# A change to a kernel

A Trainium2 kernel in raw Bass for eight cores. Each change is traced through the code before it is run; then its result is given, and at the end why.

## The inputs

From the reference program:

~~~python
D_MODEL = 1024
BATCH = 4
SEQ = 4096
DEPTH = 1
PLE_DIM = 256
HEAD_DIM = 64
DILATED_CFG = ((128, 1), (512, 4), (2048, 16))
N_GROUPS = 3
HEADS_PER_GROUP = 8
ATT_HEADS = N_GROUPS * HEADS_PER_GROUP
ATT_QKV = ATT_HEADS * HEAD_DIM
ATT_OUT = HEADS_PER_GROUP * HEAD_DIM
ROT_DIM = HEAD_DIM // 4
ROPE_THETA = 500000.0
GLA_HEADS = 4
GLA_DK = 128
GLA_DV = 256
GLA_KEY = GLA_HEADS * GLA_DK
GLA_VAL = GLA_HEADS * GLA_DV
GLA_GATE_RANK = 16
GLA_TAU = 16.0
GLA_CHUNK = 64
EPS = 1e-6
IN_SPLITS = (ATT_QKV, ATT_QKV, ATT_QKV, ATT_OUT,
             GLA_KEY, GLA_KEY, GLA_VAL, GLA_GATE_RANK, GLA_VAL,
             D_MODEL, D_MODEL)
IN_COLS = sum(IN_SPLITS)
def setup_inputs(seed: int = 0) -> dict:
    key = jax.random.key(seed)
    ks = jax.random.split(key, 18)
    f32 = jnp.float32
    def nrm(k, shape, fan_in):
        return jax.random.normal(k, shape, f32) * (fan_in ** -0.5)
    def gain(k, shape):
        return 1.0 + 0.1 * jax.random.normal(k, shape, f32)
    return {
        "x": jax.random.normal(ks[0], (BATCH, SEQ, D_MODEL), f32),
        "p": jax.random.normal(ks[1], (DEPTH, BATCH, SEQ, PLE_DIM), f32),
        "positions": jnp.broadcast_to(jnp.arange(SEQ, dtype=jnp.int32), (BATCH, SEQ)),
        "norm_g": gain(ks[2], (DEPTH, D_MODEL)),
        "w_in": nrm(ks[3], (DEPTH, D_MODEL, IN_COLS), D_MODEL),
        "qk_norm_q": gain(ks[4], (DEPTH, HEAD_DIM)),
        "qk_norm_k": gain(ks[5], (DEPTH, HEAD_DIM)),
        "gla_gate_w2": nrm(ks[6], (DEPTH, GLA_GATE_RANK, GLA_KEY), GLA_GATE_RANK),
        "gla_gate_b": 0.1 * jax.random.normal(ks[7], (DEPTH, GLA_KEY), f32),
        "gla_norm_g": gain(ks[8], (DEPTH, GLA_DV)),
        "w_att_proj": nrm(ks[9], (DEPTH, ATT_OUT, D_MODEL), ATT_OUT),
        "w_gla_proj": nrm(ks[10], (DEPTH, GLA_VAL, D_MODEL), GLA_VAL),
        "w_out": nrm(ks[11], (DEPTH, D_MODEL, D_MODEL), D_MODEL),
        "ple_norm_g": gain(ks[12], (DEPTH, D_MODEL)),
        "w_ple_gate": nrm(ks[13], (DEPTH, D_MODEL, D_MODEL), D_MODEL),
        "w_ple": nrm(ks[14], (DEPTH, PLE_DIM, D_MODEL), PLE_DIM),
    }
~~~

## The kernel

This version passes the check below. Parts that the changes do not touch are left out, as marked.

~~~python
import numpy as np
import ml_dtypes
import concourse.bass as bass
import concourse.mybir as mybir
from concourse.bass_utils import run_bass_kernel_spmd
F32 = mybir.dt.float32
BF16 = mybir.dt.bfloat16
I32 = mybir.dt.int32
AF = mybir.ActivationFunctionType
ALU = mybir.AluOpType
AX = mybir.AxisListType
NPBF = ml_dtypes.bfloat16
D = 1024
T = 2048
NT = T // 128
# ... lines 16 to 41 left out
        self.J = B - 16 // d
# ... lines 43 to 88 left out
class Memory:
    def __init__(self, nc):
# ... lines 91 to 94 left out
        self.banks = [nc.alloc_psum_tensor("bank%d" % i, [128, 512], F32).ap() for i in range(8)]
        self.bankb = [b.bitcast(BF16) for b in self.banks]
    def dram(self, nc):
        def din(name, shape, dt):
            return nc.dram_tensor(name, list(shape), dt, kind="ExternalInput").ap()
# ... lines 100 to 121 left out
        self.scru = nc.dram_tensor("scru", [T, D], BF16, kind="Internal").ap()
        self.scr = {4: nc.dram_tensor("scr4", [T, 520], BF16, kind="Internal").ap(),
                    16: nc.dram_tensor("scr16", [T, 520], BF16, kind="Internal").ap()}
# ... lines 125 to 136 left out
        self.ident = self.cbf[:, 0:128]
# ... lines 138 to 153 left out
        self.pTb = [self.alloc("pTb", [128, T], BF16)]
# ... lines 155 to 188 left out
    def sbuf_gla(self, tables, base):
# ... lines 190 to 193 left out
        self.ktT = [second[:, 8192 + k * 512:8192 + (k + 1) * 512] for k in range(8)]
# ... lines 195 to 202 left out
        self.ek = self.ring("ek", 2, [128, 512], F32)
        self.glr = self.alloc("glr", [128, 512], BF16)
        self.w2s = self.alloc("w2s", [128, 512], BF16)
        self.ktk4 = self.ring("ktk", 2, [128, 4, 4, 128], BF16)
# ... lines 207 to 209 left out
        qt = self.alloc("qtT", [128, 8, 4, 128], BF16)
        self.qtT = [qt[:, k] for k in range(8)]
        self.xn = [qt[:, 2 * k:2 * k + 2].rearrange("p a i t -> p (a i t)") for k in (2, 3)]
        late = self.alloc("late", [128, 2, 1024], BF16)
        self.U = self.alloc("U", [128, 4, 256], F32)
        vg = self.alloc("vg", [128, 2, 1024], BF16)
        am = self.alloc("am", [128, 2, 512], BF16)
        ubst = self.alloc("ubst", [128, 2, 8, 128], BF16)
        ubb = self.alloc("ubb", [128, 2, 1024], BF16)
        self.dec = self.alloc("dec", [128, 4, 16], F32)
        self.ss1 = self.alloc("ssx", [128, 32], F32)
        self.nr = self.ring("nr", 5, [128, 4], F32)
        self.ss3 = self.alloc("ss", [128, 4], F32)
        self.Sb = [late[:, k] for k in range(2)]
        self.vg = [vg[:, k] for k in range(2)]
# ... lines 225 to 231 stand in the diff
        self.kd = [[k[:, i] for i in range(4)] for k in self.kd4]
        self.xt += [ubst.rearrange("p a c t -> p (a c t)").bitcast(F32), self.U.rearrange("p h e -> p (h e)")]
# ... lines 234 to 251 left out
        self.ubT = self.hTh.rearrange("p c t -> p (c t)").rearrange("p (j c t) -> p j c t", c=8, t=128)
        self.top = base
        self.wfc = self.ring("wfc", 3, [128, 28, 128], BF16)
        self.sg = self.ring("sg", 2, [128, 512], F32)
# ... lines 256 to 268 left out
    def sbuf_final(self, base, limit):
        first = self.hTo.rearrange("p c t -> p (c t)").bitcast(F32)
        second = self.hTh.rearrange("p c t -> p (c t)").bitcast(F32)
        self.x1 = [(first if J < 8 else second)[:, (J % 8) * 1024:(J % 8 + 1) * 1024] for J in range(NT)]
# ... lines 273 to 275 left out
        self.xnT = [(third if J < 8 else fourth)[:, (J % 8) * 1024:(J % 8 + 1) * 1024].rearrange("p (c t) -> p c t", t=128)
                    for J in range(NT)]
        self.o5 = self.ring("of", 2, [128, D], F32)
        self.xn5 = self.ring("xm", 2, [128, D], BF16)
# ... lines 280 to 284 left out
        self.ss5 = self.alloc("ss", [128, NT], F32)
        self.sg5 = self.xt5[0:2]
# ... lines 287 to 290 left out
SIGNALS = (
    "cbf_in", "ngb_in", "w2_in", "const_b", "pos_in", "x_in0", "x_in1", "x_in2", "x_in3", "wgl_in", "wk_in0", "wk_in1", "wq_in", "wv_in", "w1_in", "w2_in0", "w2_in1", "w2_in2",
    "x_sq", "x_ln", "x_rs", "xn", "x_tr", "hT",
    "posf", "ang", "angstep", "angle", "table",
    "v_one", "k_mm", "v_mm", "q_mm", "k_free", "v_free", "q_free", "sqk", "sqq", "ssq", "lnv", "rs", "rt1", "rt2",
# ... lines 296 to 307 stand in the diff
    sp_attention(nc, m, s)
    sp_final(nc, m, s)
def sp_gla(nc, m, s):
    sp = nc.sync
    def x_load(t):
        j = X_ORDER[t]
        if t >= 4:
            sp.wait_ge(s["xn"], t - 3)
        sp.dma_start(out=m.xt[t % 4], in_=m.xs[j * 128:(j + 1) * 128, :]).then_inc(s["x_in%d" % (t % 4)], 16)
    for dst, src in ((m.w2rep, m.w2_d), (m.parts, m.parts_d), (m.gbT, m.gb_d)):
        sp.dma_start(out=dst, in_=src).then_inc(s["w2_in"], 16)
    x_load(0)
    x_load(1)
    sp.dma_start(out=m.cbf, in_=m.cbf_d).then_inc(s["cbf_in"], 16)
    sp.dma_start(out=m.ngb, in_=m.ng_d).then_inc(s["ngb_in"], 16)
    x_load(2)
    x_load(3)
    sp.wait_ge(s["wk_in0"], 32)
    for t in range(4, 8):
        x_load(t)
    for dst, src in ((m.trif, m.trif_d), (m.gqb, m.gq_d), (m.gkb, m.gk_d), (m.gqk, m.gqk_d), (m.gnb, m.gn_d)):
# ... lines 329 to 334 stand in the diff
    sp.dma_start(out=m.invt, in_=m.invf).then_inc(s["pos_in"], 16)
def sp_attention(nc, m, s):
    sp = nc.sync
    last = GRP[2][0]
    for i, a, b, c, e in iterations():
        if b is not None and b.d == 1 and not b.halo:
            if b.J == 0:
                for k in range(3):
                    sp.wait_ge(s["st_out%d" % k], 16 * len(range(k, 32, 3)))
            if b.J >= 3:
                sp.wait_ge(s["pv"], 4 * (32 + b.J - 3) + 4)
            for nat, dd in ((m.nat4, 4), (m.nat16, 16)):
                sp.dma_start(out=nat[b.J % 3].rearrange("p b e -> p (b e)"),
                             in_=m.scr[dd][b.J * 128:(b.J + 1) * 128, :]).then_inc(s["nat_in%d" % (b.J % 3)], 16)
        if a is not None and a.d == 1 and not a.halo:
            if a.J == 0:
                sp.wait_ge(s["k_mm"], last.n + 1)
# ... lines 352 to 359 stand in the diff
            row0 = (512 * c.J + c.r) if c.d == 4 else c.r
            sp.dma_start(out=m.scr[c.d][row0:row0 + 127 * c.d + 1:c.d, :],
                         in_=m.ost[c.m % 3].rearrange("p b e -> p (b e)")).then_inc(s["st_out%d" % (c.m % 3)], 16)
FC_PART = ((4, 0), (8, 4), (8, 12), (8, 20))
def sp_final(nc, m, s):
# ... lines 365 to 374 stand in the diff
    pe_z(nc, m, s)
    pe_merge(nc, m, s)
    pe_final(nc, m, s)
def hT_wait(eng, s, n):
    eng.wait_ge(s["hT"], n)
def attn_project(nc, m, s, b, tile, col, done):
    pe = nc.tensor
    W = m.wbuf[b.gidx % 2][:, :, col:col + 512]
# ... lines 383 to 385 left out
    for c in range(8):
        mm = pe.matmul(m.banks[tile % 3], lhsT=m.hsrc(b.L0, 128, b.d, c), rhs=W[:, c, :], start=(c == 0), stop=(c == 7))
    mm.then_inc(s[done], 1)
def pe_attention(nc, m, s):
    pe = nc.tensor
    def transposes(b):
        pvw = m.bankb[3].rearrange("p (w c t) -> p w c t", w=2, t=128)
        if b.n >= 1:
            pe.wait_ge(s["kT"], b.n)
        if b.m >= 1:
            pe.wait_ge(s["qT"], b.m)
        if b.d == 1 and b.J >= 3:
            pe.wait_ge(s["ua"], b.J - 2)
        pe.wait_ge(s["rot"], b.n + 1)
        for w in range(1 if b.halo else 2):
            flat = m.kqn[b.n % 3][:, w].rearrange("p h e -> p (h e)")
            for c in range(4):
                t = pe.transpose(out=pvw[:, w, c, :], in_=flat[:, c * 128:(c + 1) * 128], identity=m.ident)
        t.then_inc(s["tr"], 1)
    def out_transposes(e):
        pvt = m.bankb[3][:, 0:512].rearrange("p (c t) -> p c t", t=128)
        flat = m.uab[e.J % 2].rearrange("p h e -> p (h e)")
        pe.wait_ge(s["uab"], 2 * e.J + 2)
        last = GRP[2][min(e.J + 3, 16)]
        pe.wait_ge(s["kT"], last.n + 1)
        pe.wait_ge(s["qT"], last.m + 1)
        if e.J >= 1:
            pe.wait_ge(s["ua"], e.J)
        for k in range(4):
            t = pe.transpose(out=pvt[:, k, :], in_=flat[:, k * 128:(k + 1) * 128], identity=m.ident)
        t.then_inc(s["ua_tr"], 1)
    def scores(b, st):
# ... lines 418 to 428 left out
        for pi in range(2):
            hp = 2 * st + pi
            for kk, kt in ((0, pkT), (1, kT)):
# ... lines 432 to 435 left out
                mm = pe.matmul(yb[:, reg], lhsT=kt[64:128, hp, :], rhs=qT[64:128, hp, :], start=False, stop=end,
                               skip_group_check=True)
        mm.then_inc(s["scores"], 1)
    def others(b, st):
        J = b.J
# ... lines 441 to 446 left out
        pe.matmul(out, lhsT=m.ident, rhs=m.nat4[J % 3][:, st, :], start=True, stop=False, skip_group_check=True)
        pe.matmul(out, lhsT=m.ident, rhs=m.nat16[J % 3][:, st, :], start=False, stop=False, skip_group_check=True)
    def pv(b, st, which):
        e = 4 * b.m + 2 * st + which
        V, pV, PT = m.V[b.n % 7], m.V[(b.n - 1) % 7], m.PT[e % 4]
        bank = m.banks[6 + st]
# ... lines 453 to 457 left out
        for pi in range(2):
            h = 2 * (2 * st + pi) + which
            reg = bank[:, (h % 4) * 65:(h % 4) * 65 + 65]
            pe.matmul(reg, lhsT=PT[:, (2 * pi) * 128:(2 * pi + 1) * 128], rhs=pV[:, h, :], start=(b.d != 1), stop=False,
                      skip_group_check=True)
# ... lines 463 to 479 stand in the diff
        if i in GROUP_START[1:3]:
            pe.wait_ge(s["w2_in%d" % (GROUP_START.index(i) - 1)], 96)
# ... lines 482 to 487 left out
        if e is not None:
            out_transposes(e)
# ... lines 490 to 497 left out
        if c is not None:
            if c.d == 1:
                others(c, 1)
            pv(c, 1, 0)
# ... lines 502 to 509 stand in the diff
                pe.wait_ge(s["k_free"], NB)
                pe.wait_ge(s["v_free"], NB)
# ... lines 512 to 516 left out
def unit_tile(u):
    return (u // 4) % 2 * 4 + u % 4
def pe_gla(nc, m, s):
    pe = nc.tensor
    pe.wait_ge(s["cbf_in"], 16)
    def x_transposes(t):
        pe.wait_ge(s["xn"], t + 1)
        if t >= 26:
            pe.wait_ge(s["hT"], t)
        elif t >= 2:
            pe.wait_ge(s["hT"], t - 1)
        pv = m.bankb[x_bank(t)].rearrange("p (c t) -> p c t", t=128)
        for c in range(8):
            x = pe.transpose(out=pv[:, c, :], in_=m.xn_of(t)[:, c * 128:(c + 1) * 128], identity=m.ident)
        x.then_inc(s["x_tr"], 1)
    def gate_rows(g, bank):
        if g >= 6:
            pe.wait_ge(s["ktT"], 4 * g)
        hT_wait(pe, s, min(4 * g + 4, 32))
        hs = unit_tokens(m, 4 * g)
        for c in range(8):
            mm = pe.matmul(bank, lhsT=m.Wglr[:, c, :], rhs=hs[c], start=(c == 0), stop=(c == 7))
        mm.then_inc(s["glr_ps"], 1)
    def logits(u):
# ... lines 541 to 544 left out
        if u >= 21:
            pe.wait_ge(s["qtT"], u - 16)
        pe.matmul(m.banks[0], lhsT=m.w2s[:, h * 128:(h + 1) * 128], rhs=m.glr, start=True, stop=True).then_inc(
            s["lgt_ps"], 1)
    def k_proj(u):
        h = u % 4
        bank = m.banks[(1, 3)[u % 2] if u < 16 else 1]
# ... lines 552 to 561 left out
        for c in range(8):
            mm = pe.matmul(bank, lhsT=m.Wkg[:, c, h * 128:(h + 1) * 128], rhs=hs[c], start=(c == 0), stop=(c == 7))
        mm.then_inc(s["k_ps"], 1)
    def q_proj(u):
        h = u % 4
        bank = m.banks[3 if u < 20 else 0]
        if 17 <= u < 20:
            pe.wait_ge(s["qtT"], u - 16)
        if u == 16:
            pe.wait_ge(s["ktT"], 16)
# ... lines 572 to 574 left out
        hs = unit_tokens(m, u)
        for c in range(8):
# ... lines 577 to 591 stand in the diff
        t.then_inc(s["kt_ps"], 1)
    def halo_rows(c):
        if c == 0:
            pe.wait_ge(s["ktk"], 16)
            pe.wait_ge(s["hT"], 26)
        if c >= 2:
            pe.wait_ge(s["gt"], c - 1)
        for k in range(16):
            it, i = 3 - k // 4, k % 4
            mm = pe.matmul(m.banks[6 + c % 2], lhsT=m.xg[k][:, c * 128:(c + 1) * 128], rhs=m.kd[it][i],
                           start=(k == 0), stop=(k == 15))
        mm.then_inc(s["gt_ps"], 1)
    def halo_state(c):
        pe.wait_ge(s["gt"], c + 1)
# ... lines 606 to 608 left out
        for h in range(4):
            mm = pe.matmul(m.banks[4 + h // 2][:, (h % 2) * 256:(h % 2 + 1) * 256], lhsT=m.GT[c % 2][:, h * 128:(h + 1) * 128],
# ... lines 611 to 613 left out
    def values(j):
        for half in range(2):
# ... lines 616 to 620 left out
            for c in range(8):
                mm = pe.matmul(m.banks[3 + half], lhsT=m.hTo[:, c, j * 128:(j + 1) * 128],
                               rhs=m.Wvg[:, c, half * 512:(half + 1) * 512], start=(c == 0), stop=(c == 7))
            mm.then_inc(s["v_ps"], 1)
    def inner(j):
        n, i = j // 4, j % 4
        pe.wait_ge(s["qtT"], 4 * n + 4)
        pe.wait_ge(s["ktT"], 16 + 4 * n + 4)
        if j == 0:
            pe.wait_ge(s["sb0"], 2)
        else:
            pe.wait_ge(s["am"], j)
        for h in range(4):
            u = 16 + 4 * n + h
            mm = pe.matmul(m.banks[5][:, h * 128:(h + 1) * 128], lhsT=m.ktT[unit_tile(u)][:, i * 128:(i + 1) * 128],
                           rhs=m.qtT[unit_tile(u)][:, i, :], start=True, stop=True)
# ... lines 637 to 643 stand in the diff
                h = 2 * hp + hh
                mm = pe.matmul(m.banks[3 + hp][:, hh * 256:(hh + 1) * 256], lhsT=m.ktk[4 * (n % 2) + i][:, h, :],
                               rhs=m.vg[j % 2][:, h * 256:(h + 1) * 256], start=True, stop=True)
            mm.then_inc(s["kv_ps"], 1)
    def outputs(j):
        n, i = j // 4, j % 4
        pe.wait_ge(s["am"], j + 1)
        pe.wait_ge(s["vg"], 2 * j + 2)
        for hp in range(2):
            if j == 0:
                pe.wait_ge(s["gt"], 8)
            else:
                pe.wait_ge(s["ubb"], 4 * (j - 1) + 2 * hp + 2)
            for hh in range(2):
# ... lines 658 to 660 left out
                if j >= 1:
                    pe.wait_ge(s["Sb"], 4 * (j - 1) + h + 1)
                pe.matmul(reg, lhsT=m.qtT[unit_tile(u)][:, i, :], rhs=m.Sb[(j + 1) % 2][:, h * 256:(h + 1) * 256],
                          start=True, stop=False)
# ... lines 665 to 682 stand in the diff
    gate_rows(0, m.banks[4])
    k_proj(0)
    pe.wait_ge(s["w2part"], 7)
    logits(0)
    for u in range(16):
# ... lines 688 to 694 left out
        if u >= 1:
            k_transposes(u - 1)
        for t in X_STEPS[1 + u]:
            x_transposes(t)
    for x in range(4):
# ... lines 700 to 702 left out
        if x == 0:
            k_proj(u)
            k_transposes(15)
# ... lines 706 to 712 stand in the diff
            halo_state(2 * x - 1)
        halo_rows(2 * x + 1)
        if X_STEPS[17 + x]:
            x_transposes(X_STEPS[17 + x][1])
# ... lines 717 to 735 stand in the diff
            k_proj(u)
        if j == 12:
            pe.wait_ge(s["w1_in"], 96)
            pe.wait_ge(s["qtT"], 16)
            pe.wait_ge(s["ef"], 32)
            attn_project(nc, m, s, ALLB[0], ALLB[0].kt, 512, "k_mm")
        if j == 14:
            pe.wait_ge(s["ktT"], 32)
            attn_project(nc, m, s, ALLB[0], ALLB[0].vt, 1024, "v_mm")
# ... lines 745 to 757 stand in the diff
    tg, which, fc = Z_TILES[k]
    W = m.Wzg if which == "g" else m.Wza
    if k >= 8:
        pe.wait_ge(s["sz"], k - 7)
    for c in range(8):
        mm = pe.matmul(m.banks[k % 8], lhsT=W[:, c, fc * 128:(fc + 1) * 128],
                       rhs=m.hTo[:, c, tg * 512:(tg + 1) * 512], start=(c == 0), stop=(c == 7))
    mm.then_inc(s["z_ps"], 1)
# ... lines 766 to 772 left out
def pe_merge(nc, m, s):
    pe = nc.tensor
    for it in range(32):
# ... lines 776 to 783 left out
        B = [m.banks[(4 * it + k) % 8] for k in range(4)]
        for p, (poff, nk, goff) in enumerate(((0, 4, 4), (12, 8, 20))):
# ... lines 786 to 798 left out
            for c in range(8):
                mm = pe.matmul(B[2 * p + 1], lhsT=wt[:, goff + c, :], rhs=m.hTo[:, c, tok], start=(c == 0), stop=(c == 7))
            mm.then_inc(s["y_ps"], 1)
def pe_final(nc, m, s):
# ... lines 803 to 805 left out
    pe.wait_ge(s["sg"], 62)
    def out_proj(J):
        if J % 4 == 0:
            pe.wait_ge(s["yT"], 29 + J // 4)
        for half in range(2):
            if J >= 2:
                pe.wait_ge(s["x1"], 2 * (J - 2) + half + 1)
            for c in range(8):
# ... lines 814 to 855 stand in the diff
def act_program(nc, m, s):
    act_gla(nc, m, s)
# ... lines 858 to 863 left out
def act_turns(nc, m, s, lo, hi):
# ... lines 865 to 872 left out
    for i, a, b, c, e in iterations():
        if not lo <= i < hi:
            continue
        if i == 0:
            act.wait_ge(s["kv_ps"], 30)
            act.wait_ge(s["qtT"], 16)
# ... lines 879 to 885 stand in the diff
        if own_before is not None:
            inverse_root(own_before.n + own_before.m + 1)
# ... lines 888 to 920 left out
def act_gla(nc, m, s):
# ... lines 922 to 933 left out
        for k, dst in enumerate((m.sinT, m.cosT)):
# ... lines 935 to 940 left out
    def gate(u):
        ef = m.ef[u % 2]
        act.wait_ge(s["lgt_ps"], u + 1)
        if u >= 2:
            act.wait_ge(s["ek"], u - 1)
        if u >= 18:
            act.wait_ge(s["qtT"], u - 17)
            act.wait_ge(s["dec"], u - 17)
        if u == 0:
            act.wait_ge(s["negb"], 1)
        act.activation(out=ef, in_=m.banks[0], func=AF.Exp, scale=-1.0, bias=m.negb[:, u % 4:u % 4 + 1]).then_inc(s["ef"], 1)
        act.wait_ge(s["ef"], u + 1)
        act.activation(out=ef, in_=ef, func=AF.Ln, bias=1.0).then_inc(s["sp"], 1)
# ... lines 954 to 975 left out
    def values(j):
        for half in range(2):
# ... lines 978 to 981 left out
            act.activation(out=m.vg[j % 2][:, half * 512:(half + 1) * 512], in_=m.banks[3 + half], func=AF.Copy).then_inc(
                s["vg"], 1)
    def states(j):
        for h in range(4):
            act.wait_ge(s["U"], 4 * j + h + 1)
            act.wait_ge(s["dec"], 4 * (j // 4) + h + 1)
            if j >= 1:
                act.wait_ge(s["o_ps"], 2 * (j - 1) + h // 2 + 1)
            act.activation(out=m.Sb[j % 2][:, h * 256:(h + 1) * 256], in_=m.U[:, h, :], func=AF.Copy,
                           scale=m.dec[:, h, j:j + 1]).then_inc(s["Sb"], 1)
    def norms(j):
        for h in range(4):
            act.wait_ge(s["o_ps"], 2 * j + h // 2 + 1)
            if h == 0 and j >= 1:
                act.wait_ge(s["ubb"], 4 * j)
# ... lines 997 to 1003 stand in the diff
        act.activation(out=m.ss3, in_=m.ss3, func=AF.Ln, scale=1.0 / 256, bias=EPS).then_inc(s["oln"], 1)
        act.wait_ge(s["oln"], j + 1)
        act.activation(out=m.ss3, in_=m.ss3, func=AF.Exp, scale=-0.5).then_inc(s["ors"], 1)
# ... lines 1007 to 1009 left out
    gate(0)
    stats(4)
    stats(5)
    for u in range(16):
        decays(u)
        gate(u + 1)
# ... lines 1016 to 1028 left out
    for half in range(2):
# ... lines 1030 to 1055 left out
def act_merge(nc, m, s):
# ... lines 1057 to 1059 left out
    for it in range(32):
        for p in range(2):
# ... lines 1062 to 1064 left out
            act.activation(out=m.sg[p], in_=m.banks[(4 * it + 2 * p + 1) % 8], func=AF.Sigmoid).then_inc(s["sg"], 1)
def act_final(nc, m, s):
# ... lines 1067 to 1069 left out
    def stats(J):
        col = m.ss5[:, J:J + 1]
        act.wait_ge(s["x1"], 2 * J + 2)
        if J >= 1:
            act.wait_ge(s["f_sq"], J)
# ... lines 1075 to 1100 stand in the diff
    dve_attention(nc, m, s)
    dve_z(nc, m, s)
    dve_merge(nc, m, s)
    dve_final(nc, m, s)
def dve_positions(nc, m, s):
# ... lines 1106 to 1109 left out
    v.tensor_tensor(out=m.ang, in0=m.posf.to_broadcast([128, NB, 8]), in1=m.invt.unsqueeze(1).to_broadcast([128, NB, 8]),
                    op=ALU.mult).then_inc(s["ang"], 1)
# ... lines 1112 to 1129 left out
def dve_tables(nc, m, s):
    v = nc.vector
    v.tensor_tensor(out=m.gprod, in0=m.gqk[:, 0:1], in1=m.gqk[:, 1:2], op=ALU.mult).then_inc(s["gprod"], 1)
    v.wait_ge(s["table"], 2)
    for w, gain in enumerate((m.gkb, m.gqb)):
        for half in range(2):
            here = slice(8 * half, 8 * half + 8)
            there = slice(8 - 8 * half, 16 - 8 * half)
            v.tensor_tensor(out=m.cosg[:, :, w, here], in0=m.cosT, in1=gain[:, here].unsqueeze(1).to_broadcast([128, NB, 8]),
                            op=ALU.mult)
            x = v.scalar_tensor_tensor(out=m.sing[:, :, w, here], in0=m.sinT, scalar=-1.0 if half == 0 else 1.0,
                                       in1=gain[:, there].unsqueeze(1).to_broadcast([128, NB, 8]), op0=ALU.mult, op1=ALU.mult)
    x.then_inc(s["gtab"], 1)
def dve_attention(nc, m, s):
# ... lines 1144 to 1153 stand in the diff
        if n_tile >= 2:
            v.wait_ge(s["lnv"], n_tile - 1)
        v.tensor_reduce(out=m.ssq[x], in_=m.sqs[x].rearrange("p (h e) -> p h e", e=64), axis=AX.X, op=ALU.add).then_inc(
            s["ssq"], 1)
    def norm_tile(n_tile, tile, n, w, done):
        bank = m.banks[tile % 3].rearrange("p (h e) -> p h e", e=64)
# ... lines 1160 to 1166 left out
        v.tensor_tensor(out=m.t16[n % 2][:, w], in0=bank[:, :, 0:16], in1=m.rs[x].to_broadcast([128, 8, 16]), op=ALU.mult)
        v.tensor_tensor(out=m.kqn[n % 3][:, w, :, 16:64], in0=bank[:, :, 16:64], in1=m.rs[x].to_broadcast([128, 8, 48]),
# ... lines 1169 to 1188 left out
        J = c.J
# ... lines 1190 to 1199 left out
    for i, a, b, c, e in iterations():
# ... lines 1201 to 1226 left out
        if e is not None:
            v.wait_ge(s["ua_tr"], e.J + 1)
            pvt = m.bankb[3][:, 0:512].rearrange("p (c t) -> p c t", t=128)
# ... lines 1230 to 1235 left out
        elif c is not None:
            merged(c, 0)
        if a is not None:
# ... lines 1239 to 1247 stand in the diff
def dve_gla(nc, m, s):
    v = nc.vector
    v.memset(m.rmask, 1.0).then_inc(s["g_zero"], 1)
    v.memset(m.nr[0], 0.0).then_inc(s["g_zero"], 1)
    v.wait_ge(s["g_zero"], 2)
    v.memset(m.rmask[:, 0:512:128], 0.0).then_inc(s["g_zero"], 1)
    def weight_parts():
        high = m.ek[0].bitcast(BF16)[:, 0:512]
        mid = m.ek[1].bitcast(BF16)[:, 0:512]
        v.wait_ge(s["w2_in"], 48)
        v.tensor_scalar(out=m.negb, in0=m.gbT, scalar1=-1.0, scalar2=None, op0=ALU.mult).then_inc(s["negb"], 1)
# ... lines 1259 to 1288 left out
    def rows(t):
        v.wait_ge(s["x_tr"], t + 1)
        v.tensor_copy(out=m.hT_of(t), in_=m.bankb[x_bank(t)].rearrange("p (c t) -> p c t", t=128)).then_inc(s["hT"], 1)
    def sums(u):
        ef, h = m.ef[u % 2], u % 4
        v.wait_ge(s["sp"], u + 1)
        if u < 16:
            v.tensor_tensor_scan(out=ef, data0=ef, data1=ef, initial=0.0, op0=ALU.add, op1=ALU.max).then_inc(s["cum"], 1)
            v.wait_ge(s["cum"], u + 1)
            if u >= 4:
                v.wait_ge(s["nr"], u - 3)
            v.scalar_tensor_tensor(out=m.nr[u // 4 + 1][:, h:h + 1], in0=ef[:, 511:512], scalar=-1.0 / 16,
                                   in1=m.nr[u // 4][:, h:h + 1], op0=ALU.mult, op1=ALU.add).then_inc(s["nr"], 1)
        else:
            v.tensor_tensor_scan(out=ef, data0=m.rmask, data1=ef, initial=0.0, op0=ALU.mult, op1=ALU.add).then_inc(s["cum"], 1)
    def keys(u):
# ... lines 1305 to 1312 stand in the diff
    def queries(u):
        bank = m.banks[3 if u < 20 else 0]
        v.wait_ge(s["q_ps"], u - 15)
        v.wait_ge(s["eq"], u - 15)
        if u >= 24:
            v.wait_ge(s["o_ps"], 2 * (4 * ((u - 24) // 4) + 4))
        if u == 20:
            v.wait_ge(s["x_tr"], 32)
        v.scalar_tensor_tensor(out=m.qtT[unit_tile(u)], in0=bank.rearrange("p (i t) -> p i t", t=128), scalar=128.0 ** -0.5,
# ... lines 1322 to 1338 stand in the diff
            v.wait_ge(s["o_ps"], 2 * (j - 1))
        v.tensor_tensor(out=m.am[j % 2], in0=m.banks[5].rearrange("p (h t) -> p h t", t=128),
                        in1=m.trif.unsqueeze(1).to_broadcast([128, 4, 128]), op=ALU.mult).then_inc(s["am"], 1)
    def states(j):
        for h in range(4):
            if h % 2 == 0:
                v.wait_ge(s["kv_ps"], 2 * j + h // 2 + 1)
            kv = m.banks[3 + h // 2][:, (h % 2) * 256:(h % 2 + 1) * 256]
            if j == 0:
                v.wait_ge(s["u0"], 2)
                v.tensor_tensor(out=m.U[:, h, :], in0=m.U[:, h, :], in1=kv, op=ALU.add).then_inc(s["U"], 1)
            else:
                v.wait_ge(s["U"], 4 * (j - 1) + h + 1)
                if j <= 15:
                    v.wait_ge(s["Sb"], 4 * (j - 1) + h + 1)
                v.scalar_tensor_tensor(out=m.U[:, h, :], in0=m.U[:, h, :], scalar=m.dec[:, h, j - 1:j], in1=kv,
                                       op0=ALU.mult, op1=ALU.add).then_inc(s["U"], 1)
# ... lines 1356 to 1372 stand in the diff
                  in_=m.Wgl.unsqueeze(2).to_broadcast([128, 8, 8, 16])).then_inc(s["wglr"], 1)
    v.wait_ge(s["ngb_in"], 16)
# ... lines 1375 to 1397 left out
    for x in range(4):
# ... lines 1399 to 1401 left out
        if x == 0:
            keys(u)
            key_rows(15)
        for t in X_STEPS[17 + x][:1]:
            rows(t)
        if x >= 1:
            keys(u)
# ... lines 1409 to 1419 stand in the diff
            s["u0"], 1)
    v.wait_ge(s["const_b"], 80)
    for j in range(16):
# ... lines 1423 to 1432 stand in the diff
        if j < 12:
            sums(u)
# ... lines 1435 to 1444 left out
        if j == 13:
            dve_angles(nc, m, s, 1)
# ... lines 1447 to 1453 stand in the diff
    v.wait_ge(s["u_in"], 256)
    for k, (tg, which, fc) in enumerate(Z_TILES):
        v.wait_ge(s["sz"], k + 1)
        if which == "g":
            dst = m.ubtok(fc, tg)
            v.tensor_tensor(out=dst, in0=dst, in1=m.sz[k % 2].rearrange("p (k t) -> p k t", t=128), op=ALU.mult).then_inc(
                s["z_out"], 1)
        else:
            dst = m.uaT[:, fc, tg * 512:(tg + 1) * 512]
            v.tensor_tensor(out=dst, in0=dst, in1=m.sz[k % 2], op=ALU.mult).then_inc(s["z_out"], 1)
def dve_merge(nc, m, s):
# ... lines 1465 to 1467 left out
    for it in range(32):
        fc, tg = it // 4, it % 4
        B = [m.banks[(4 * it + k) % 8] for k in range(4)]
# ... lines 1471 to 1473 left out
        v.tensor_tensor(out=m.y1[it % 2], in0=B[0], in1=m.sg[0], op=ALU.mult).then_inc(s["y1"], 1)
        v.wait_ge(s["sg"], 2 * it + 2)
        v.tensor_tensor(out=m.sg[1], in0=B[2], in1=m.sg[1], op=ALU.mult).then_inc(s["y2"], 1)
        v.wait_ge(s["y1"], it + 1)
        v.wait_ge(s["y2"], it + 1)
        v.tensor_tensor(out=m.yT[:, fc, tg * 512:(tg + 1) * 512], in0=m.y1[it % 2], in1=m.sg[1], op=ALU.add).then_inc(
            s["yT"], 1)
def dve_final(nc, m, s):
# ... lines 1482 to 1485 left out
    def normed(J):
        col = m.ss5[:, J:J + 1]
        v.wait_ge(s["f_root"], J + 1)
# ... lines 1489 to 1495 stand in the diff
        for half in range(2):
            hc = slice(half * 512, (half + 1) * 512)
            v.wait_ge(s["o_mm"], 2 * J + half + 1)
            v.wait_ge(s["xr_in%d" % (J % 3)], 16 * (J // 3 + 1))
            v.tensor_tensor(out=m.x1[J][:, hc], in0=m.banks[2 * (J % 2) + half], in1=m.xt5[J % 3][:, hc],
                            op=ALU.add).then_inc(s["x1"], 1)
        if J >= 1:
            normed(J - 1)
    v.wait_ge(s["x1"], 32)
    normed(15)
    for J in range(NT):
        for half in range(2):
            hc = slice(half * 512, (half + 1) * 512)
# ... lines 1509 to 1515 stand in the diff
            v.tensor_tensor(out=m.o5[J % 2][:, hc], in0=sg, in1=m.x1[J][:, hc], op=ALU.add).then_inc(s["of"], 1)
def pool_program(nc, m, s):
# ... lines 1518 to 1523 left out
def pool_gla(nc, m, s):
# ... lines 1525 to 1530 left out
    for k in range(2):
        pool.wait_ge(s["k_ps"], 2 * k + 1)
        pool.dma_start(out=m.Wqg[:, 4 * k:4 * k + 4, :], in_=columns(m, 4 * k, 4 * k + 4, C_QG, 512)).then_inc(s["wq_in"], 16)
    for k in range(4):
        pool.wait_ge(s["k_ps"], 2 * k + 5)
        c, col = 4 * (k % 2), 512 * (k // 2)
        pool.dma_start(out=m.Wvg[:, c:c + 4, col:col + 512], in_=columns(m, c, c + 4, C_VG + col, 512)).then_inc(s["wv_in"], 16)
    pool.wait_ge(s["gt_ps"], 8)
    for j in range(16):
        if j < 6:
            pool.wait_ge(s["v_ps"], 2 * j + 2)
# ... lines 1542 to 1550 stand in the diff
    pool = nc.gpsimd
    pool.wait_ge(s["o_ps"], 32)
# ... lines 1553 to 1596 left out
    for J in range(NT):
# ... lines 1598 to 1611 left out
def _host_consts(hf):
    p = np.arange(128)
    kp, qp = p[:, None], p[None, :]
    ident = np.eye(128, dtype=np.float32)
# ... lines 1616 to 1628 left out
    half = 8
# ... lines 1630 to 1650 left out
    for core in range(8):
# ... lines 1652 to 1678 left out
    for core in range(8):
# ... lines 1680 to 1682 left out
~~~

## The check

Each version is built for the chip and then run in the instruction-level simulator with its race detector on. The run must end, and the outputs must be finite and agree with the reference within bounds. A version can fail by a data race, a semaphore race, a deadlock, NaN or inf, wrong values, a read of memory that it has not written, or a refusal by the build. The simulator fills memory that was never written with NaN and refuses most reads of bytes that still belong to an earlier tile. The race detector takes semaphore waits and drains, with what follows from them, as order. Queue order serves between TensorE's matmuls and transposes, except in the row-tile case below; on another engine it does not order a compute instruction's write after an earlier compute instruction's read, whatever the distance. It also counts as data races, when nothing orders them, two engines on one PSUM bank and 32-partition quadrant, reads included; two matmuls from different row tiles of one tiling mode into one bank and quadrant; and two Pool instructions in which different Q7 cores both read or both write the same 16 partitions, the cores being counted from each operand's start partition. A wait on an engine's compute instruction covers its earlier compute instructions. Most reads of SBUF or PSUM bytes last written under another tensor's name are refused, padding included.

## Change 1, to the kernel above

~~~diff
--- before.py
+++ after.py
@@ -225,7 +225,6 @@
         self.ubb = [ubb[:, k] for k in range(2)]
         self.GT = [am[:, k] for k in range(2)]
         self.am = [g.rearrange("p (h t) -> p h t", t=128) for g in self.GT]
-        self.ubst = [ubst[:, k] for k in range(2)]
         self.ktk = [self.ktk4[k // 4][:, k % 4] for k in range(8)]
         flats = [x.rearrange("p a b -> p (a b)") for x in (late, ubb, vg)] + [self.ktk4[1].rearrange("p i h t -> p (i h t)")]
         self.kd4 = [x.rearrange("p (i f) -> p i f", f=512) for x in flats]
@@ -296,12 +295,12 @@
     "gtab", "rot", "tr", "kT", "qT", "scores", "ex", "pv", "pvA_out", "pvB_out", "rl", "uab", "ua_tr", "ua", "gprod",
     "st_out0", "st_out1", "st_out2", "nat_in0", "nat_in1", "nat_in2",
     "u_st0", "u_st1", "u_in", "g_zero", "w2part", "negb", "wglr", "glr_ps", "glr", "glrd", "glrb", "glrc", "lgt_ps", "ef",
-    "sp", "cum", "nr", "ek", "eq", "dec", "k_ps", "q_ps", "ktT", "qtT", "kt_ps", "ktk", "gt_ps", "gt", "s_ps", "u0", "sb0",
-    "U", "Sb", "v_ps", "vg", "att_ps", "am", "kv_ps", "o_ps", "osq", "oln", "ors", "ubb", "ub_ps", "ubT",
+    "sp", "cum", "nr", "ek", "eq", "dec", "k_ps", "q_ps", "ktT", "qtT", "kt_ps", "ktk", "kd_in0", "kd_in1", "kd_in2", "kd_in3", "gt_ps", "gt", "s_ps", "u0", "sb0",
+    "U", "Sb", "v_ps", "vg", "att_ps", "am", "kv_ps", "o_ps", "osq", "oln", "ors", "ubb",
     "z_ps", "sz", "z_out",
     "m_in0", "m_in1", "m_in2", "big_in", "png_in", "y_ps", "sg", "y1", "y2", "yT",
     "xr_in0", "xr_in1", "xr_in2", "o_mm", "x1", "f_sq", "f_root", "f_rec", "xm",
-    "f_tr", "xnT", "ple_mm", "pg_mm", "sg5", "sg5m", "of", "out_st0", "out_st1",
+    "xnT_in0", "xnT_in1", "ple_mm", "pg_mm", "sg5", "sg5m", "of", "out_st0", "out_st1",
 )
 def sp_program(nc, m, s):
     sp_gla(nc, m, s)
@@ -329,6 +328,16 @@
         sp.dma_start(out=dst, in_=src).then_inc(s["const_b"], 16)
     for t in range(8, 32):
         x_load(t)
+    for u in range(16, 32):
+        h = u % 4
+        sp.wait_ge(s["ktT"], u + 1)
+        if u >= 20:
+            sp.wait_ge(s["kd_in%d" % h], 16 * ((u - 16) // 4))
+        if u == 20:
+            sp.wait_ge(s["gt_ps"], 8)
+        if u >= 24:
+            sp.wait_ge(s["kv_ps"], 8 * ((u - 24) // 4) + 8)
+        sp.dma_start_transpose(out=m.ktk4[(u // 4) % 2][:, :, h, :], in_=m.ktT[unit_tile(u)]).then_inc(s["kd_in%d" % h], 16)
     sp.wait_ge(s["k_ps"], 32)
     sp.wait_ge(s["q_ps"], 16)
     sp.dma_start(out=m.posi, in_=m.posb).then_inc(s["pos_in"], 16)
@@ -352,8 +361,7 @@
                 sp.wait_ge(s["v_mm"], last.n + 1)
                 sp.wait_ge(s["u_st0"], 128)
                 sp.wait_ge(s["u_st1"], 128)
-            sp.dma_start(out=m.ubT[:, a.J].rearrange("p c t -> p (c t)"),
-                         in_=m.scru[a.J * 128:(a.J + 1) * 128, :]).then_inc(s["u_in"], 16)
+            sp.dma_start_transpose(out=m.ubT[:, a.J], in_=m.scru[a.J * 128:(a.J + 1) * 128, :]).then_inc(s["u_in"], 16)
         if c is not None and c.d != 1:
             sp.wait_ge(s["pvA_out"], c.m + 1)
             sp.wait_ge(s["pvB_out"], c.m + 1)
@@ -365,10 +373,17 @@
     sp = nc.sync
     sp.wait_ge(s["z_ps"], 48)
     sp.dma_start(out=m.pngb, in_=m.png_d).then_inc(s["png_in"], 16)
+    def normed_columns(J):
+        sp.wait_ge(s["xm"], J + 1)
+        sp.dma_start_transpose(out=m.xnT[J], in_=m.xn5[J % 2]).then_inc(s["xnT_in%d" % (J % 2)], 16)
     for J in range(NT):
         if J >= 3:
             sp.wait_ge(s["x1"], 2 * (J - 2))
         sp.dma_start(out=m.xt5[J % 3], in_=m.xs[T + J * 128:T + (J + 1) * 128, :]).then_inc(s["xr_in%d" % (J % 3)], 16)
+        if J >= 4:
+            normed_columns(J - 4)
+    for J in range(NT - 4, NT):
+        normed_columns(J)
 def pe_program(nc, m, s):
     pe_gla(nc, m, s)
     pe_attention(nc, m, s)
@@ -463,17 +478,7 @@
             mm = pe.matmul(reg, lhsT=PT[:, (2 * pi + 1) * 128:(2 * pi + 2) * 128], rhs=V[:, h, :], start=False, stop=True,
                            skip_group_check=True)
         mm.then_inc(s["pv"], 1)
-    def gla_last():
-        pe.wait_ge(s["ubb"], 64)
-        pe.wait_ge(s["vg"], 32)
-        pe.wait_ge(s["U"], 60)
-        uv = m.bankb[3].rearrange("p (c t) -> p c t", t=128)
-        for c in range(8):
-            t = pe.transpose(out=uv[:, c, :], in_=m.ubb[1][:, c * 128:(c + 1) * 128], identity=m.ident)
-        t.then_inc(s["ub_ps"], 1)
     for i, a, b, c, e in iterations():
-        if i == 2:
-            pe.wait_ge(s["ubT"], 16)
         if i == 3:
             pe.wait_ge(s["v_one"], 7)
             pe.wait_ge(s["am"], 16)
@@ -502,8 +507,6 @@
             pv(c, 1, 1)
         if a is not None and not a.halo:
             attn_project(nc, m, s, a, a.qt, 0, "q_mm")
-        if i == 1:
-            gla_last()
         if NB <= i < NB + 3:
             if i == NB:
                 pe.wait_ge(s["w2_in2"], 96)
@@ -577,15 +580,10 @@
             mm = pe.matmul(bank, lhsT=m.Wqg[:, c, h * 128:(h + 1) * 128], rhs=hs[c], start=(c == 0), stop=(c == 7))
         mm.then_inc(s["q_ps"], 1)
     def k_transposes(u):
-        bank = (2, 5)[u % 2] if u < 16 else 2
-        tv = m.bankb[bank][:, 0:512].rearrange("p (i t) -> p i t", t=128)
+        tv = m.bankb[(2, 5)[u % 2]][:, 0:512].rearrange("p (i t) -> p i t", t=128)
         pe.wait_ge(s["ktT"], u + 1)
-        if u >= 17:
-            pe.wait_ge(s["ktk"], u)
-        elif u >= 2:
+        if u >= 2:
             pe.wait_ge(s["ktk"], u - 1)
-        if 16 <= u < 20:
-            pe.wait_ge(s["hT"], min(30 + 2 * (u - 16), 32))
         src = m.ktT[unit_tile(u)]
         for i in range(4):
             t = pe.transpose(out=tv[:, i, :], in_=src[:, i * 128:(i + 1) * 128], identity=m.ident)
@@ -637,7 +635,9 @@
         mm.then_inc(s["att_ps"], 1)
     def state_sum(j):
         n, i = j // 4, j % 4
-        pe.wait_ge(s["ktk"], 16 + 4 * n + 4)
+        if i == 0:
+            for h in range(4):
+                pe.wait_ge(s["kd_in%d" % h], 16 * (n + 1))
         for hp in range(2):
             pe.wait_ge(s["vg"], 2 * j + hp + 1)
             for hh in range(2):
@@ -665,18 +665,6 @@
                 mm = pe.matmul(reg, lhsT=m.am[j % 2][:, h, :], rhs=m.vg[j % 2][:, h * 256:(h + 1) * 256],
                                start=False, stop=True)
             mm.then_inc(s["o_ps"], 1)
-    def out_transposes(j):
-        pe.wait_ge(s["ubb"], 4 * j + 4)
-        pe.wait_ge(s["ktk"], min(20 + j + 1, 32))
-        if j == 14:
-            pe.wait_ge(s["vg"], 32)
-            pe.wait_ge(s["U"], 60)
-        elif j >= 1:
-            pe.wait_ge(s["ubT"], j)
-        uv = m.bankb[4 if j == 14 else 2].rearrange("p (c t) -> p c t", t=128)
-        for c in range(8):
-            t = pe.transpose(out=uv[:, c, :], in_=m.ubb[j % 2][:, c * 128:(c + 1) * 128], identity=m.ident)
-        t.then_inc(s["ub_ps"], 1)
     for t in X_STEPS[0]:
         x_transposes(t)
     pe.wait_ge(s["wglr"], 1)
@@ -706,7 +694,7 @@
             q_proj(u)
         halo_rows(2 * x)
         if X_STEPS[17 + x]:
-            pe.wait_ge(s["ktk"], 16 + max(0, x - 1))
+            pe.wait_ge(s["ktk"], 16)
             x_transposes(X_STEPS[17 + x][0])
         if x >= 1:
             k_proj(u)
@@ -717,19 +705,12 @@
         if x >= 1:
             q_proj(u)
         halo_state(2 * x)
-        if x >= 1:
-            k_transposes(u - 1)
     halo_state(7)
-    k_transposes(19)
     for j in range(16):
         u = 20 + j
         if j < 12 and j % 4 == 0:
             gate_rows(5 + j // 4, m.banks[1])
         values(j)
-        if 1 <= j < 13:
-            if j >= 2:
-                pe.wait_ge(s["ubT"], j - 1)
-            k_transposes(u - 1)
         inner(j)
         if j < 12:
             logits(u)
@@ -745,13 +726,10 @@
         if j < 15:
             state_sum(j)
         if j == 15:
-            pe.wait_ge(s["ubT"], 14)
             attn_project(nc, m, s, ALLB[1], ALLB[1].kt, 512, "k_mm")
         outputs(j)
         if j < 12:
             q_proj(u)
-        if j >= 1:
-            out_transposes(j - 1)
 Z_TILES = [(tg, which, fc) for tg in range(4) for which, n in (("g", 8), ("a", 4)) for fc in range(n)]
 def z_product(nc, m, s, k):
     pe = nc.tensor
@@ -814,42 +792,29 @@
                 mm = pe.matmul(m.banks[2 * (J % 2) + half], lhsT=m.yT[:, c, J * 128:(J + 1) * 128],
                                rhs=m.Wo[:, c, half * 512:(half + 1) * 512], start=(c == 0), stop=(c == 7))
             mm.then_inc(s["o_mm"], 1)
-    def transposes(J):
-        pe.wait_ge(s["xm"], J + 1)
-        if J >= 2:
-            pe.wait_ge(s["xnT"], J - 1)
-        tv = m.bankb[4 + J % 2].rearrange("p (c t) -> p c t", t=128)
-        for c in range(8):
-            t = pe.transpose(out=tv[:, c, :], in_=m.xn5[J % 2][:, c * 128:(c + 1) * 128], identity=m.ident)
-        t.then_inc(s["f_tr"], 1)
     def ple(J):
         for half in range(2):
             if J >= 2:
                 pe.wait_ge(s["sg5m"], 2 * (J - 2) + half + 1)
             for c in range(2):
-                mm = pe.matmul(m.banks[4 * (J % 2) + half], lhsT=m.pTb[c][:, J * 128:(J + 1) * 128],
+                mm = pe.matmul(m.banks[4 * (1 - J % 2) + half], lhsT=m.pTb[c][:, J * 128:(J + 1) * 128],
                                rhs=m.Wpl[:, c, half * 512:(half + 1) * 512], start=(c == 0), stop=(c == 1))
             mm.then_inc(s["ple_mm"], 1)
     def gate(J):
-        pe.wait_ge(s["xnT"], J + 1)
+        pe.wait_ge(s["xnT_in%d" % (J % 2)], 16 * (J // 2 + 1))
         for half in range(2):
             if J >= 2:
                 pe.wait_ge(s["sg5"], 2 * (J - 2) + half + 1)
             for c in range(8):
-                mm = pe.matmul(m.banks[4 * (J % 2) + 2 + half], lhsT=m.xnT[J][:, c, :],
+                mm = pe.matmul(m.banks[4 * (1 - J % 2) + 2 + half], lhsT=m.xnT[J][:, c, :],
                                rhs=m.Wpg[:, c, half * 512:(half + 1) * 512], start=(c == 0), stop=(c == 7))
             mm.then_inc(s["pg_mm"], 1)
     for J in range(NT):
         out_proj(J)
-        if J >= 2:
-            transposes(J - 2)
-    pe.wait_ge(s["x1"], 30)
+    pe.wait_ge(s["x1"], 28)
     ple(0)
-    transposes(14)
+    gate(0)
     pe.wait_ge(s["x1"], 32)
-    gate(0)
-    transposes(15)
-    pe.wait_ge(s["xnT"], 16)
     for J in range(1, NT):
         ple(J)
         gate(J)
@@ -879,7 +844,7 @@
             act.wait_ge(s["gtab"], 1)
         own_before = ALLB[i - 1] if 1 <= i <= NB and not ALLB[i - 1].halo else None
         if i == 3:
-            act.wait_ge(s["ubT"], 16)
+            act.wait_ge(s["u_st0"], 128)
             act.wait_ge(s["u_st1"], 128)
         if c is not None:
             act_exp(nc, m, s, c, 0)
@@ -997,7 +962,7 @@
             if 4 * j + h >= 1:
                 act.wait_ge(s["osq"], 4 * j + h)
             if h == 0 and j >= 2:
-                act.wait_ge(s["ub_ps"], j - 1)
+                act.wait_ge(s["u_st%d" % (j % 2)], 16 * (j // 2))
             act.activation(out=m.ubb[j % 2][:, h * 256:(h + 1) * 256], in_=m.banks[6 + h // 2][:, (h % 2) * 256:(h % 2 + 1) * 256], func=AF.Square,
                            accum_out=m.ss3[:, h:h + 1]).then_inc(s["osq"], 1)
         act.wait_ge(s["osq"], 4 * j + 4)
@@ -1075,26 +1040,17 @@
         act.activation(out=m.junk5, in_=m.x1[J], func=AF.Square, accum_out=col).then_inc(s["f_sq"], 1)
         act.wait_ge(s["f_sq"], J + 1)
         act.activation(out=col, in_=col, func=AF.Sqrt, scale=1.0 / D, bias=EPS).then_inc(s["f_root"], 1)
-    def transposed(J):
-        act.wait_ge(s["f_tr"], J + 1)
-        tv = m.bankb[4 + J % 2].rearrange("p (c t) -> p c t", t=128)
-        act.activation(out=m.xnT[J], in_=tv, func=AF.Copy).then_inc(s["xnT"], 1)
     def gate(J):
         for half in range(2):
             hc = slice(half * 512, (half + 1) * 512)
             act.wait_ge(s["pg_mm"], 2 * J + half + 1)
             if J >= 2:
                 act.wait_ge(s["of"], 2 * (J - 2) + half + 1)
-            act.activation(out=m.sg5[J % 2][:, hc], in_=m.banks[4 * (J % 2) + 2 + half], func=AF.Sigmoid).then_inc(s["sg5"], 1)
+            act.activation(out=m.sg5[J % 2][:, hc], in_=m.banks[4 * (1 - J % 2) + 2 + half], func=AF.Sigmoid).then_inc(s["sg5"], 1)
     for J in range(NT):
         stats(J)
-        if J >= 2:
-            transposed(J - 2)
-    transposed(14)
     act.wait_ge(s["x1"], 32)
-    gate(0)
-    transposed(15)
-    for J in range(1, NT):
+    for J in range(NT):
         gate(J)
 def dve_program(nc, m, s):
     dve_gla(nc, m, s)
@@ -1144,10 +1100,6 @@
     dve_turns(nc, m, s, 1, NB + 4)
 def dve_turns(nc, m, s, lo, hi):
     v = nc.vector
-    def gla_last():
-        v.wait_ge(s["ub_ps"], 16)
-        v.wait_ge(s["u_st1"], 112)
-        v.tensor_copy(out=m.ubst[1], in_=m.bankb[3].rearrange("p (c t) -> p c t", t=128)).then_inc(s["ubT"], 1)
     def sums(n_tile, sq_sem, sq_count):
         x = n_tile % 2
         v.wait_ge(s[sq_sem], sq_count)
@@ -1239,9 +1191,8 @@
             norm_tile(a.n + a.m, a.kt, a.n, 0, "k_free")
             if a.halo:
                 rotary(a)
-        if i == 1:
-            gla_last()
         if i == 2:
+            v.wait_ge(s["u_st0"], 128)
             v.wait_ge(s["u_st1"], 128)
         if c is not None and c.d == 1:
             merged(c, 1)
@@ -1305,8 +1256,10 @@
         bank = m.banks[(1, 3)[u % 2] if u < 16 else 1]
         v.wait_ge(s["k_ps"], u + 1)
         v.wait_ge(s["ek"], u + 1)
-        if u >= 8:
+        if 8 <= u < 24:
             v.wait_ge(s["kt_ps"], u - 7)
+        if u >= 24:
+            v.wait_ge(s["kd_in%d" % (u % 4)], 16 * ((u - 24) // 4 + 1))
         if u >= 24:
             v.wait_ge(s["att_ps"], 4 * ((u - 24) // 4) + 4)
         v.tensor_tensor(out=m.ktT[unit_tile(u)], in0=bank, in1=m.ek[u % 2], op=ALU.mult).then_inc(s["ktT"], 1)
@@ -1322,17 +1275,10 @@
                                in1=m.ef[u % 2].rearrange("p (i t) -> p i t", t=128), op0=ALU.mult, op1=ALU.mult).then_inc(
             s["qtT"], 1)
     def key_rows(u):
-        bank = (2, 5)[u % 2] if u < 16 else 2
         h = u % 4
-        tv = m.bankb[bank][:, 0:512].rearrange("p (i t) -> p i t", t=128)
+        tv = m.bankb[(2, 5)[u % 2]][:, 0:512].rearrange("p (i t) -> p i t", t=128)
         v.wait_ge(s["kt_ps"], u + 1)
-        if u < 16:
-            dst = m.kd4[u // 4][:, :, h * 128:(h + 1) * 128]
-        else:
-            dst = m.ktk4[(u // 4) % 2][:, :, h, :]
-        if u >= 24:
-            v.wait_ge(s["kv_ps"], 2 * (4 * ((u - 24) // 4) + 4))
-        v.tensor_copy(out=dst, in_=tv).then_inc(s["ktk"], 1)
+        v.tensor_copy(out=m.kd4[u // 4][:, :, h * 128:(h + 1) * 128], in_=tv).then_inc(s["ktk"], 1)
     def band(j):
         v.wait_ge(s["att_ps"], j + 1)
         if j >= 2:
@@ -1356,17 +1302,11 @@
     def out_norm(j):
         v.wait_ge(s["ors"], j + 1)
         if j >= 2:
-            v.wait_ge(s["ub_ps"], j - 1)
+            v.wait_ge(s["u_st%d" % (j % 2)], 16 * (j // 2))
         for h in range(4):
             v.scalar_tensor_tensor(out=m.ubb[j % 2][:, h * 256:(h + 1) * 256],
                                    in0=m.banks[6 + h // 2][:, (h % 2) * 256:(h % 2 + 1) * 256],
                                    scalar=m.ss3[:, h:h + 1], in1=m.gnb, op0=ALU.mult, op1=ALU.mult).then_inc(s["ubb"], 1)
-    def out_rows(j):
-        v.wait_ge(s["ub_ps"], j + 1)
-        if j >= 2:
-            v.wait_ge(s["u_st%d" % (j % 2)], 16 * (j // 2))
-        uv = m.bankb[4 if j == 14 else 2].rearrange("p (c t) -> p c t", t=128)
-        v.tensor_copy(out=m.ubst[j % 2], in_=uv).then_inc(s["ubT"], 1)
     weight_parts()
     v.wait_ge(s["wgl_in"], 16)
     v.tensor_copy(out=m.Wglr.rearrange("p c (r n) -> p c r n", n=16),
@@ -1409,11 +1349,8 @@
         for t in X_STEPS[17 + x][1:]:
             rows(t)
         queries(u)
-        if x >= 1:
-            key_rows(u - 1)
         for t in X_STEPS[18 + x]:
             normalise(t)
-    key_rows(19)
     for half in range(2):
         v.wait_ge(s["s_ps"], 8)
         v.tensor_copy(out=m.U[:, 2 * half:2 * half + 2, :], in_=m.banks[4 + half].rearrange("p (h e) -> p h e", e=256)).then_inc(
@@ -1423,10 +1360,6 @@
         u = 20 + j
         if j < 12 and j % 4 == 0:
             gate_parts(5 + j // 4, m.banks[1])
-        if j >= 2:
-            out_rows(j - 2)
-        if 1 <= j < 13:
-            key_rows(u - 1)
         if j >= 1:
             out_norm(j - 1)
         band(j)
@@ -1447,7 +1380,6 @@
         if j == 14:
             dve_tables(nc, m, s)
     out_norm(15)
-    out_rows(14)
 def dve_z(nc, m, s):
     v = nc.vector
     v.wait_ge(s["ua"], 16)
@@ -1489,7 +1421,7 @@
         v.reciprocal(out=col, in_=col).then_inc(s["f_rec"], 1)
         v.wait_ge(s["f_rec"], J + 1)
         if J >= 2:
-            v.wait_ge(s["f_tr"], J - 1)
+            v.wait_ge(s["xnT_in%d" % (J % 2)], 16 * (J // 2))
         v.scalar_tensor_tensor(out=m.xn5[J % 2], in0=m.x1[J], scalar=col, in1=m.pngb, op0=ALU.mult, op1=ALU.mult).then_inc(
             s["xm"], 1)
     for J in range(NT):
@@ -1509,7 +1441,7 @@
             sg = m.sg5[J % 2][:, hc]
             v.wait_ge(s["sg5"], 2 * J + half + 1)
             v.wait_ge(s["ple_mm"], 2 * J + half + 1)
-            v.tensor_tensor(out=sg, in0=m.banks[4 * (J % 2) + half], in1=sg, op=ALU.mult).then_inc(s["sg5m"], 1)
+            v.tensor_tensor(out=sg, in0=m.banks[4 * (1 - J % 2) + half], in1=sg, op=ALU.mult).then_inc(s["sg5m"], 1)
             v.wait_ge(s["sg5m"], 2 * J + half + 1)
             if J >= 2:
                 v.wait_ge(s["out_st%d" % (J % 2)], 16 * (J // 2))
@@ -1542,9 +1474,8 @@
             o, col = ((512, C_KA + 1024), (1024, C_VA + 1024), (0, C_QA + 1024))[j // 2]
             c = 4 * (j % 2)
             pool.dma_start(out=m.wbuf[0][:, c:c + 4, o:o + 512], in_=columns(m, c, c + 4, col, 512)).then_inc(s["w1_in"], 16)
-        pool.wait_ge(s["ubT"], j + 1)
-        pool.dma_start(out=m.scru[j * 128:(j + 1) * 128, :],
-                       in_=m.ubst[j % 2].rearrange("p c t -> p (c t)")).then_inc(s["u_st%d" % (j % 2)], 16)
+        pool.wait_ge(s["ubb"], 4 * j + 4)
+        pool.dma_start(out=m.scru[j * 128:(j + 1) * 128, :], in_=m.ubb[j % 2]).then_inc(s["u_st%d" % (j % 2)], 16)
         if j == 14:
             pool_ones(nc, m, s)
 def pool_attention(nc, m, s):
~~~

### Trace

1. The diff in order.
- `Memory`: `self.ubst` views dropped; the allocation stays.
- `SIGNALS`: `ub_ps`, `ubT`, `f_tr`, `xnT` out; `kd_in0..3`, `xnT_in0..1` in.
- `sp_gla`: DMA transposes of `ktT` into `ktk4` for u = 16..31.
- `sp_attention`: the `scru` load becomes a transpose.
- `sp_final`: transposes of `xn5` into `xnT`.
- PE attention: `gla_last` (bank 3) and its waits go.
- PE GLA: `k_transposes` ends at u = 15; `state_sum` waits on `kd_in`; `out_transposes` goes, as do several `ktk`/`ubT` waits.
- PE final: transposes go; banks for `ple`/`gate` flip.
- ACT and DVE: matching copies go; `ubb` reuse waits on `u_st*`.
- Pool: stores `ubb` directly after `ubb >= 4*j + 4`.

2. `kd_in` counts. Each h gets units 16+h, 20+h, 24+h, 28+h. SP waits `kd_in%d >= 16*((u-16)//4)`: 16 at u = 20, 32 at 24, 48 at 28, so one DMA is in flight per semaphore. The Trainium skill's DMA page says that only the full 16 means the data landed, and that two in-flight DMAs must not share a count. `state_sum` waits 16*(n+1): 16, 32, 48, 64. These counts are sound.

3. Slots. Units 20..23 write `ktk4[1]`, which is `kd4[3]` during the halo; `gt_ps >= 8` at u = 20 covers all halo_rows. Unit 24 overwrites `ktk4[0]` after `kv_ps >= 8` (j = 0..3), unit 28 overwrites `ktk4[1]` after 16 (j = 4..7). `keys(24)` overwrites `ktT` slot 0 after `kd_in0 >= 16`, and `keys(28)` slot 4 after 32. `keys(23)` asks `kt_ps >= 16`, the new final count. No SP cycle: u = 31 needs `ktT` 32 (j = 11) and `kv_ps` 16 (j = 7), neither needing a later SP item.

4. `ubb`. For j = 2, ACT and DVE wait `u_st0 >= 16`; j = 3 waits `u_st1 >= 16`; j = 15 waits 112. Pool stores j after `ubb` 4*j+4, and each half has one store in flight. Final counts are 128 and 128, which SP awaits before reading `scru`. Does attention memory over `ubb` get written before 128? DVE waits both at i == 2 and ACT at i == 3; the layout lines are left out, so nothing is concluded.

5. Bank 3 after `gla_last`. `transposes` waits `rot >= b.n + 1`, a DVE instruction issued in attention, after `states(14)`. `outputs(15)` already made PE wait `vg >= 32`. The suspicion closes there. Bank 2 for the projection at j = 15: its last reader would be a DVE `rows` copy from before the j loop, and PE has since waited `am`. That closes too.

6. Final phase. `ple(0)` uses banks 4, 5 and `gate(0)` uses 6, 7; `out_proj` uses 0..3. J = 1 uses 0..3 only after `x1 >= 32`. J = 2 waits `sg5m` 1, 2 and `sg5` 1, 2. `xnT_in0 >= 16` guards gate 0; J = 15 waits `xnT_in1 >= 128`, and eight DMAs supply it. `normed(2)` waits `xnT_in0 >= 16`, issued by SP at iteration 4, which needs `x1 >= 4`; this is no cycle. All transposes issue from SP, one stream.

7. Waits that left with `k_transposes(16..19)`. The old block held `pe.wait_ge(s["ktT"], u + 1)`. `k_transposes(19)` stood right after `halo_state(7)`, so PE had waited `ktT >= 20` before the j loop. The next PE instruction group is now `gate_rows(5 + j // 4, m.banks[1])` at j = 0, that is g = 5 into bank 1.

8. Who used bank 1 last? `k_proj(u)` writes `m.banks[(1, 3)[u % 2] if u < 16 else 1]`, so units 16..19 all use bank 1. DVE `keys(19)` reads it: `tensor_tensor(out=m.ktT[...], in0=bank, ...)`, incrementing `ktT` to 20. Does `gate_rows(5)` wait for that? Its text is `if g >= 6: pe.wait_ge(s["ktT"], 4 * g)`; g = 5 skips it. Then `hT_wait(pe, s, min(4 * g + 4, 32))` asks `hT >= 24`, long met. For g = 6 and 7 the explicit 24 and 28 still serve; only g = 5 depended on the removed 20.

9. Could another PE wait in x = 3 cover `keys(19)`? After `k_proj(19)` PE runs `halo_rows(7)` (`gt >= 6`), `q_proj(19)` (`qtT >= 3`, which is `queries(18)`, issued before `keys(19)`), `halo_state(6)` (`gt >= 7`) and `halo_state(7)` (`gt >= 8`). Is `gt` a DVE count after `keys(19)`? The DVE code following `keys(u)` in x = 3 is shown: `rows`, `queries(u)`, `normalise`, then a wait `s_ps >= 8`, itself behind `halo_state(7)`. No `gt` copy appears there, so the last one falls to ACT. ACT's printed gate waits for these units reach `qtT` u-17, not `ktT` 20. Some `halo_state` and `q_proj` lines, and the ACT copies, are left out; nothing printed reaches `keys(19)`.

10. Could `x_transposes` help? It waits `hT`. The old guard `min(30 + 2*(u-16), 32)` reached 32 by u = 17, so the `rows` copies appear finished before x = 3, and they precede `keys(19)` on DVE anyway. So the PE write of bank 1 in `gate_rows(5)` and the DVE read in `keys(19)` are unordered. The Trainium skill's PSUM page says TensorE writing and VectorE reading one bank and quadrant at once is a collision, with no arbitration. The destination spans all partitions, so every quadrant is shared.

11. Weighing. Counts for the new DMAs, `ubb` stores and final banks hold. Step 8 is a missing edge on every schedule: the wait `ktT >= 20` left with the removed block and g = 5 has no wait of its own. A detector based on ordering should report it even when timing is kind. The unseen lines in step 9 leave some doubt. The forecast is a data race on PSUM bank 1 between `gate_rows(5)` and `keys(19)`.

Verdict before the run: it fails with a data race (chance of passing: 17 in 100).

### Result

The version failed with a data race.

~~~text
PsumBankConflict: PSUM bank conflict (core 0): PE WRITE(bank1) and the earlier DVE READ(bank1) both use PSUM bank 1, partitions 0-31, and nothing orders them: the earlier instruction is DVE instruction #166 and engine PE is only synchronized with DVE instructions through #165.
Prior Instruction I-13348 : DVE TensorTensor out=[dt.bfloat16@wbuf_17_59_set+9728:[[12288, 128], [1, 512]]] in=[dt.float32@bank1_set:[[512, 128], [1, 512]], dt.float32@ek_76_118_set:[[512, 128], [1, 512]]] op=AluOpType.mult  update:S[s_ktT]++1
Current Instruction I-1451 :  PE Matmult out=[dt.float32@bank1_set:[[512, 128], [1, 512]]] in=[dt.bfloat16@hTo_13_55_set+512:[[16384, 128], [1, 512]], dt.bfloat16@Wglr_82_124_set:[[1024, 128], [1, 128]]] start_tensor_calc=True stop_tensor_calc=False tile_size=(128, 128) tile_position=(0, 0) 
~~~

## Trying a fix

Step 8 found it: PE's bank 1 write is the first matmul of `gate_rows(5)`, and DVE #166 is `keys(19)`, writing `ktT` tile 3 at 9728 = 8192 + 3*512. PE knows DVE only through #165. The deleted `k_transposes(19)` supplied `ktT` 20 and, through `ktk` 19, `queries(19)`.

~~~diff
--- before.py
+++ after.py
@@ -534,5 +534,5 @@
         x.then_inc(s["x_tr"], 1)
     def gate_rows(g, bank):
-        if g >= 6:
+        if g >= 5:
             pe.wait_ge(s["ktT"], 4 * g)
         hT_wait(pe, s, min(4 * g + 4, 32))
@@ -707,4 +707,5 @@
         halo_state(2 * x)
     halo_state(7)
+    pe.wait_ge(s["qtT"], 4)
     for j in range(16):
         u = 20 + j
~~~

With g = 5 the wait asks `ktT` 20, which `keys(19)` supplies from a projection already issued, so no cycle arises. The wait for `qtT` 4 also orders the bank 3 read of `queries(19)`, and the earlier `rows`, before `values(0)`. Both counts are reachable before `s_ps` 8 matters to DVE. The risk is a hidden fault: `k_proj(21)` onward and attention writes over the old `ubb` rest on left-out lines. Chance of passing: 74 in 100.

The patched version passed the check.

The pass confirms that the edge from `keys(19)` to `gate_rows(5)` was missing; the patched version was not run on a chip. It cures the fault but adds more order to `gate_rows(5)` than that fault needs. DVE issues `keys(19)` before `queries(19)`, so `qtT` 4 already implies `ktT` 20 and the `g >= 5` hunk is redundant beside it. The wait for `qtT` 4 also holds `gate_rows(5)` behind `queries(19)`, as `ktk` 19 did before the change. `values(0)` writes bank 3, which `queries(19)` reads, so it must follow that read in any case; whether its left-out waits already see to that is not printed.

## Why change 1 failed

The deciding rule is in the message and on the Trainium skill's PSUM page: TensorE writing and VectorE reading one bank and quadrant must be ordered. Before the change, `if g >= 6` skipped g = 5 as well, and `k_transposes(19)`, ahead of the j loop, held the order. That page says the hardware does not arbitrate, so a chip could raise `PSUM_COLLISION` or read wrong keys. How often they would overlap there is not run.

The trace in hindsight. The forecast was right. Steps 7 and 8 decided it, and they hold. Step 9's list is one call short: for x = 3 PE runs `halo_state(5)` between `k_proj(19)` and `halo_rows(7)`. Its printed wait is `gt >= 6`, the same as that of `halo_rows(7)`, so the conclusion does not change.

Three passages rested on left-out lines: step 4 on the layout over `ubb`, step 5 on the bank 2 reader ("would be a DVE `rows` copy") and on the first `rot` ("issued in attention", though `dve_attention` as printed starts at turn 1 and the call for turn 0 is left out), and step 9 on `gt` ("falls to ACT"). The message settles the doubt of step 9: no unseen wait reaches #166. The patched version keeps the other accesses of steps 2 to 6, so those closures stand under the check.

To carry over. When a change removes a block on one engine, list every semaphore threshold it waited for, then check the first trip of each later user of any PSUM bank or buffer that those thresholds protected, above all users whose own wait is conditional and skips that trip. The bank need not be one that the block used: `k_transposes(19)` wrote bank 2, and the race was on bank 1.
